# A change to a kernel

A Trainium2 kernel in raw Bass. Each change is traced through the code before it is run; then its result is given, and at the end why.

## The inputs

From the reference program:

~~~python
D_MODEL = 1024
BATCH = 1
SEQ = 512
DEPTH = 2
N_EVEN = (DEPTH + 1) // 2
N_ODD = DEPTH // 2
D_FF = 2816
MIX_WIDTH = D_MODEL
ATTN_WIDTH = MIX_WIDTH // 2
DIFF_HEADS = 4
DIFF_HEAD_DIM = ATTN_WIDTH // (2 * DIFF_HEADS)
DIFF_V_DIM = 2 * DIFF_HEAD_DIM
POOL_WIDTH = MIX_WIDTH - ATTN_WIDTH
POOL_GROUPS = 4
POOL_GROUP_DIM = POOL_WIDTH // POOL_GROUPS
POOL_WINDOWS = (2, 4, 8, 16)
EVEN_IN = 3 * ATTN_WIDTH + POOL_WIDTH
CONV_WIDTH = 3
CONV_DIM = D_MODEL
Q_BLOCK = 128
EPS = 1e-6
kernel_name = "hybrid_diffattn_pool_shortconv_macaron"
_drawn_inputs = setup_inputs
def setup_inputs(seed: int = 0) -> dict:
    key = jax.random.key(seed)
    ks = iter(jax.random.split(key, 32))
    f32 = jnp.float32
    def nrm(shape, fan_in):
        return jax.random.normal(next(ks), shape, f32) * (fan_in ** -0.5)
    def gain(shape):
        return jnp.ones(shape, f32) + 0.05 * jax.random.normal(next(ks), shape, f32)
    return {
        "x": jax.random.normal(next(ks), (BATCH, SEQ, D_MODEL), f32),
        "ffn1_norm": gain((DEPTH, D_MODEL)),
        "ffn1_w_gate": nrm((DEPTH, D_MODEL, D_FF), D_MODEL),
        "ffn1_w_up": nrm((DEPTH, D_MODEL, D_FF), D_MODEL),
        "ffn1_w_down": nrm((DEPTH, D_FF, D_MODEL), D_FF),
        "ffn2_norm": gain((DEPTH, D_MODEL)),
        "ffn2_w_gate": nrm((DEPTH, D_MODEL, D_FF), D_MODEL),
        "ffn2_w_up": nrm((DEPTH, D_MODEL, D_FF), D_MODEL),
        "ffn2_w_down": nrm((DEPTH, D_FF, D_MODEL), D_FF),
        "mix_norm": gain((DEPTH, D_MODEL)),
        "even_w_in": nrm((N_EVEN, D_MODEL, EVEN_IN), D_MODEL),
        "even_w_out": nrm((N_EVEN, MIX_WIDTH, D_MODEL), MIX_WIDTH),
        "q_gain": gain((N_EVEN, DIFF_HEAD_DIM)),
        "k_gain": gain((N_EVEN, DIFF_HEAD_DIM)),
        "subln_gain": gain((N_EVEN, DIFF_V_DIM)),
        "lambda_q1": 0.1 * jax.random.normal(next(ks), (N_EVEN, DIFF_HEAD_DIM), f32),
        "lambda_k1": 0.1 * jax.random.normal(next(ks), (N_EVEN, DIFF_HEAD_DIM), f32),
        "lambda_q2": 0.1 * jax.random.normal(next(ks), (N_EVEN, DIFF_HEAD_DIM), f32),
        "lambda_k2": 0.1 * jax.random.normal(next(ks), (N_EVEN, DIFF_HEAD_DIM), f32),
        "w_pool": nrm((N_EVEN, POOL_GROUPS, POOL_GROUP_DIM, POOL_GROUP_DIM), POOL_GROUP_DIM),
        "pool_scale": gain((N_EVEN, POOL_WIDTH)),
        "odd_w_in": nrm((N_ODD, D_MODEL, 3 * CONV_DIM), D_MODEL),
        "conv_w": nrm((N_ODD, CONV_WIDTH, CONV_DIM), CONV_WIDTH),
        "odd_w_out": nrm((N_ODD, CONV_DIM, D_MODEL), CONV_DIM),
    }
def setup_inputs(seed=0):
    import zlib
    import numpy as np
    out = dict(_drawn_inputs(seed))
    spreads = {}
    factors = {'lambda_k2': 3.644}
    for name, (base, spread) in spreads.items():
        noise = np.random.default_rng([zlib.crc32(name.encode()), seed]).standard_normal(out[name].shape)
        drawn = base * np.exp(spread * noise) if base else spread * noise
        out[name] = __import__('jax').numpy.asarray(drawn.astype(out[name].dtype))
    for name, factor in factors.items():
        out[name] = (out[name] * factor).astype(out[name].dtype)
    return out
~~~

## The kernel

This version passes the check below. Parts that the changes do not touch are left out, as marked.

~~~python
from contextlib import ExitStack
import concourse.bass as bass
from concourse import mybir
F32 = mybir.dt.float32
F32R = mybir.dt.float32r
ALU = mybir.AluOpType
ACT = mybir.ActivationFunctionType
AX_X = mybir.AxisListType.X
P = 128
D = 1024
T = 512
FF = 2816
NB = D // P
TB = T // P
FT = FF // P
HEADS = 4
HD = 64
WINDOWS = (2, 4, 8, 16)
CONV = 3
EPS = 1e-6
LAM_INIT = 0.8 - 0.6
MASKED = -1e30
RING = 4
UNIT = 8 * P
PAD = 8
DOWN_UNITS = (6, 6, 5, 5)
DOWN_FIRST = (0, 6, 12, 17)
GATE_BANKS = (0, 2)
RES_BANKS = (4, 5)
STAT_BANK = 6
SPREAD_BANK = 7
Q_BANK = U_BANK = 0
K_BANK = POOL_BANK = 1
V_BANK = 2
SCORE_BANKS = (2, 4)
OUT_BANKS = (6, 7)
WT0, Y0, V0, Q0, K0, POOLED, WPOOL = 1, 5, 13, 17, 19, 20, 21
NORM_ROWS = 6 * NB
COL_CONV = NORM_ROWS
COL_PSCALE = COL_CONV + CONV * NB
COL_QGAIN = COL_PSCALE + HEADS
COL_KGAIN, COL_SUB, N_COLS = COL_QGAIN + 1, COL_QGAIN + 2, COL_QGAIN + 3
def build(nc, x_in, ffn1_norm, ffn1_w_gate, ffn1_w_up, ffn1_w_down, ffn2_norm, ffn2_w_gate,
# ... lines 44 to 55 left out
    with ExitStack() as ctx:
        def sb(name, shape, dt=F32):
# ... lines 58 to 60 left out
        with nc.sbuf_tensor("x_tok", [P, TB, D], F32) as x_tok:
            pass
        with nc.sbuf_tensor("sq_qk", [P, 2, T], F32) as sq_qk:
# ... lines 64 to 66 left out
        gx = sb("gx", [P, NB, 2, T], F32R)
# ... lines 68 to 70 left out
        R = sb("R", [P, T])
        acc = sb("acc", [P, T])
        gbuf = sb("gbuf", [P, PAD + T])
        zbuf = sb("zbuf", [P, PAD + T])
        ubuf = sb("ubuf", [P, T])
        sqbuf = sb("sqbuf", [P, T])
        obuf = sb("obuf", [P, T])
        probs = sb("probs", [P, 2, 2, T])
        ident = sb("ident", [P, P])
# ... lines 80 to 82 left out
        rows = sb("rows", [N_COLS, P])
        cols = sb("cols", [P, N_COLS])
# ... lines 85 to 97 left out
        lam_rows = sb("lam_rows", [P, 4, HD])
        lam_prod = sb("lam_prod", [P, 2, HD])
        lam_sum = sb("lam_sum", [P, 2])
        lam_exp = sb("lam_exp", [P, 2])
        lam_pair = sb("lam_pair", [P, 2])
        sub_gain = sb("sub_gain", [P, 1])
        ps = ctx.enter_context(nc.psum_tensor("ps", [P, 8, T], F32))
# ... lines 105 to 111 stand in the diff
         v_hi, v_ready, q_hi, q_sq, q_taken, k_sq, k_taken, u_taken,
         qk_stats, qk_ms, qk_root, qk_diag, qk_spread, k_scaled, k_hi, k_ready,
# ... lines 114 to 122 stand in the diff
                "v_hi v_ready q_hi q_sq q_taken k_sq k_taken u_taken "
                "qk_stats qk_ms qk_root qk_diag qk_spread k_scaled k_hi k_ready "
# ... lines 125 to 133 stand in the diff
            return 16 * (rnd + 1) + (16 * NB if phase in ("odd_out", "ffn3") else 0)
        def units_used(rnd, slot):
# ... lines 136 to 141 stand in the diff
            return (gbuf, zbuf)[g % 2][:, PAD:]
        block = ctx.enter_context(nc.Block())
        @block.sync
        def _(sp):
            def load(rnd, slot, *parts, first=False):
                if not first:
                    sp.wait_ge(lo_done, RING * (rnd - 1) + slot + 1)
                at = 0
                for src in parts:
                    _, blocks, n = src.shape
                    sp.dma_start(raw[:, slot, at:at + blocks * n].rearrange("p (a n) -> p a n", a=blocks),
                                 src).then_inc(raw_in[slot], 16)
                    at += blocks * n
# ... lines 155 to 160 stand in the diff
                r1 = r0 + FT // 2
                def two_tiles(i, first=False):
                    for s in range(2):
                        load(r0 + i, 2 * s, columns(w_gate[layer], (2 * i + s) * P), first=first)
# ... lines 165 to 170 stand in the diff
                    for s in range(RING):
                        load(r1 + m, s, columns(w_down[layer], m * P, DOWN_FIRST[s], DOWN_UNITS[s]))
            def out_projection(name, w):
# ... lines 174 to 179 stand in the diff
            r0 = start["even"]
            for s in range(RING):
                load(r0, s, columns(even_w_in[0], 2 * T, 2 * s, 2, T))
            for n in range(3 * HEADS):
                head, kind = divmod(n, 3)
                load(r0 + 1 + n // RING, n % RING, columns(even_w_in[0], (0, T, 3 * T)[kind] + head * P))
                if n == 2:
                    sp.wait_ge(norm_ms, 2)
                    sp.dma_start(acc[:, :].rearrange("p (g d) -> p g d", g=HEADS),
                                 w_pool[0].rearrange("g c d -> c g d")).then_inc(wpool_in, 16)
# ... lines 190 to 201 left out
        def _(pool):
# ... lines 203 to 208 left out
            pool.wait_ge(consts, 6)
            pool.affine_select(out=ident[:, :], in_=ident[:, :], compare_op=ALU.not_equal, fill=1.0,
                               base=0, pattern=[[-1, P]], channel_multiplier=1).then_inc(consts, 1)
            pool.affine_select(out=mask[:, :], in_=mask[:, :], compare_op=ALU.is_ge, fill=MASKED,
                               base=0, pattern=[[-1, P]], channel_multiplier=1).then_inc(consts, 1)
            pool.wait_ge(consts, 8)
            pool.memset(halves[0:HD, 0:1], 1.0).then_inc(consts, 1)
            pool.wait_ge(consts, 9)
            pool.memset(halves[HD:P, 1:2], 1.0).then_inc(consts, 1)
            pool.wait_ge(consts, 10)
# ... lines 219 to 224 stand in the diff
                pe.matmul(dst, lhs[0], rhs[0], start=begin, stop=False)
                pe.matmul(dst, lhs[0], rhs[1], start=False, stop=False)
                return pe.matmul(dst, lhs[1], rhs[0], start=False, stop=end)
            def weight(slot, i, n=P):
                return whi[:, slot, i * n:(i + 1) * n], wlo[:, slot, i * n:(i + 1) * n]
            def gxb(k, a=0, b=T):
                return gx[:, k, 0, a:b], gx[:, k, 1, a:b]
            def hb(k, a=0, b=T, p0=0, p1=P):
                return h[p0:p1, k, 0, a:b], h[p0:p1, k, 1, a:b]
            def column_block(rnd, slot, bank, norm=None):
                pe.wait_ge(lo_done, RING * rnd + slot + 1)
                for k in range(NB):
                    if norm is not None:
                        pe.wait_ge(gx_ready, NB * norm + k + 1)
                    last = product(ps[:, bank, :], weight(slot, k), gxb(k), k == 0, k == NB - 1)
                last.then_inc(w_used, 1)
            def stats_of_norm(r):
                pe.wait_ge(sq_added, NB * (r + 1))
                for tb in range(TB):
                    last = pe.matmul(ps[:, STAT_BANK, tb:tb + 1], acc[:, tb * P:(tb + 1) * P], ones[:, 0:1],
                                     start=True, stop=True)
                last.then_inc(norm_stats, 1)
            def spread_of_norm(r):
                pe.wait_ge(norm_diag, r + 1)
                pe.matmul(ps[:, SPREAD_BANK, :], ones[:, :], obuf[:, :], start=True,
                          stop=True).then_inc(norm_spread, 1)
            def transpose_result(m, s, first=False):
# ... lines 252 to 254 left out
                for tb in range(TB):
                    last = pe.transpose(ps[:, OUT_BANKS[s], tb * P:(tb + 1) * P],
                                        fin(s)[:, tb * P:(tb + 1) * P], ident[:, :])
                last.then_inc(outT_ps, 1)
            def ffn(f):
# ... lines 260 to 262 left out
                def two_tiles(i, first=False):
                    for s in range(2):
                        new = first and s == 0
                        if not first:
                            pe.wait_ge(up_scaled, FT * f + 2 * i + s - 1)
                        column_block(r0 + i, 2 * s, GATE_BANKS[s], phase - 1 if new else None)
                        if new:
                            stats_of_norm(phase - 1)
# ... lines 271 to 295 stand in the diff
                        down_tile(2 + s, s)
                    with pe.Fori(2, NB // 2) as i:
                        for s in range(2):
                            m = 2 * i + s
                            transpose_result(m - 2, s)
# ... lines 301 to 316 stand in the diff
                for c in range(2):
                    p0, p1 = c * HD, (c + 1) * HD
                    last = product(ps[:, SCORE_BANKS[qb % 2] + c, 0:(qb + 1) * P],
                                   hb(Q0 + hd % 2, qb * P, (qb + 1) * P, p0, p1),
                                   hb(K0, 0, (qb + 1) * P, p0, p1), True, True)
                last.then_inc(scores_ready, 1)
            def transpose_weights(hd, qb):
# ... lines 324 to 326 left out
                for kb in range(qb + 1):
                    last = pe.transpose(ps[:, STAT_BANK, kb * P:(kb + 1) * P],
                                        probs[:, qb % 2, 0, kb * P:(kb + 1) * P], ident[:, :])
                last.then_inc(wt_ps, 1)
            def even_mixer():
# ... lines 332 to 346 left out
                for st in range(HEADS + 2):
# ... lines 348 to 409 left out
                    if 0 <= prev < HEADS:
# ... lines 411 to 415 left out
                        for kb in range(TB):
                            last = product(ps[:, SPREAD_BANK, kb * P:T], hb(V0 + kb, prev * P, (prev + 1) * P),
                                           hb(WT0 + kb, kb * P, T), kb == 0, kb == TB - 1)
                        last.then_inc(o_ps, 1)
                    if cur < HEADS:
                        pe.wait_ge(k_sq, cur + 1)
                        if prev < 0:
                            pe.wait_ge(norm_ready, 2)
                        for j in range(2):
                            for tb in range(TB):
                                last = pe.matmul(ps[:, STAT_BANK, 4 * tb + 2 * j:4 * tb + 2 * j + 2],
# ... lines 427 to 435 stand in the diff
                    for s in range(2):
                        if not first:
                            pe.wait_ge(group_taken, 2 * i + s - 1)
                        for q in range(RING):
                            pe.wait_ge(lo_done, RING * (r0 + 2 * i + s) + q + 1)
                            for j in range(2):
                                k = 2 * q + j
                                if first and s == 0:
                                    pe.wait_ge(gx_ready, 4 * NB + k + 1)
                                for kind in range(3):
                                    last = product(ps[:, 3 * s + kind, :], weight(q, 3 * j + kind), gxb(k),
                                                   k == 0, k == NB - 1)
                            last.then_inc(w_used, 1)
                            if first and s == 0 and q == 1:
                                stats_of_norm(4)
                        if first and s == 0:
                            spread_of_norm(4)
# ... lines 453 to 475 stand in the diff
            ffn(2)
            odd_mixer()
            ffn(3)
        @block.scalar
        def _(act):
            def round_unit(rnd, slot, blocks=NB, first=False, phase=None):
                act.wait_ge(raw_in[slot], loaded(rnd, phase))
                if not first:
                    act.wait_ge(w_used, units_used(rnd - 1, slot))
                act.activation(whi[:, slot, 0:blocks * P], raw[:, slot, 0:blocks * P],
# ... lines 486 to 496 stand in the diff
                act.wait_ge(ms_ready, count)
                act.activation(sd[:, :, 0:n], ms[:, :, 0:n], ACT.Sqrt).then_inc(done, 1)
            def ffn(f):
# ... lines 500 to 502 left out
                def activate(t):
                    act.wait_ge(gate_scaled, FT * f + t + 1)
                    act.activation(gbuf[:, PAD:], gbuf[:, PAD:], ACT.Silu).then_inc(silu_done, 1)
                    act.wait_ge(cols_ready, 1)
                    act.wait_ge(h_new, FT * f + t + 1)
# ... lines 508 to 521 stand in the diff
                round_unit(r1 - 1, 3, phase=name)
                activate(FT - 2)
                for s in range(RING):
                    round_unit(r1, s, DOWN_UNITS[s], phase=name)
                activate(FT - 1)
                def next_tile(m):
                    for s in range(RING):
                        round_unit(r1 + m + 1, s, DOWN_UNITS[s], phase=name)
                if f < 3:
                    with act.Fori(0, NB - 1) as m:
                        next_tile(m)
# ... lines 533 to 539 stand in the diff
                    store_result(NB - 2, 0)
                    store_result(NB - 1, 1)
                if f < 3:
                    blocks = 6 if f == 2 else NB
                    after = "odd" if f == 2 else None
                    round_unit(r1 + NB, 0, blocks, phase=after)
                    round_unit(r1 + NB, 1, blocks, phase=after)
                    residual(phase, NB - 1)
            def out_projection(name, phase):
                with act.Fori(0, NB // RING) as i:
# ... lines 550 to 558 stand in the diff
                              probs[:, s, 0, :].rearrange("p (b n) -> p b n", b=TB)).then_inc(stored[s], 16)
            def exps(hd, qb):
# ... lines 561 to 563 left out
                for c in range(2):
                    last = act.activation(probs[:, qb % 2, c, 0:(qb + 1) * P],
                                          ps[:, SCORE_BANKS[qb % 2] + c, 0:(qb + 1) * P], ACT.Exp,
                                          scale=qscale[:, qb, c:c + 1], bias=nbias[:, qb % 2, c:c + 1],
# ... lines 568 to 576 left out
            def even_mixer():
# ... lines 578 to 589 left out
                for st in range(HEADS + 2):
# ... lines 591 to 628 left out
                    if 0 <= prev < HEADS:
# ... lines 630 to 632 left out
                        act.activation(sqbuf[:, :], ps[:, SPREAD_BANK, :], ACT.Square).then_inc(o_sq, 1)
                    if cur < HEADS:
                        root(qk_ms, cur + 1, 4, qk_root)
                        act.wait_ge(pooled_new, cur + 1)
                        act.activation(h[:, POOLED, 0, :], pooled(cur), ACT.Copy).then_inc(pooled_hi, 1)
                out_projection("even_out", 2)
# ... lines 639 to 650 stand in the diff
                group(0, stats=True)
                with act.Fori(1, NB - 1) as g:
# ... lines 653 to 678 stand in the diff
            ffn(2)
            odd_mixer()
            ffn(3)
        @block.vector
        def _(dve):
            steps = [0]
            def then(instruction):
                steps[0] += 1
                instruction.then_inc(step, 1)
                dve.wait_ge(step, steps[0])
            def split_unit(rnd, slot, blocks=NB):
# ... lines 690 to 707 stand in the diff
            def clear_acc():
                then(dve.memset(acc[:, :], 0.0))
            def inverse_root(n, ms_done, root_done, count):
                a, b, c, d = rs[:, :, 0:n], nt[:, :, 0:n], ms[:, :, 0:n], sd[:, :, 0:n]
                dve.wait_ge(ms_done, count)
                dve.wait_ge(root_done, count)
# ... lines 714 to 733 left out
            def ffn(f):
# ... lines 735 to 737 left out
                def hidden(t, s):
# ... lines 739 to 746 left out
                    dve.tensor_tensor(ubuf[:, :], gbuf[:, PAD:], ubuf[:, :], ALU.mult).then_inc(h_new, 1)
                    dve.wait_ge(hhi_done, FT * f + t + 1)
                    dve.tensor_tensor(h[:, t, 1, :], ubuf[:, :], h[:, t, 0, :],
                                      ALU.subtract).then_inc(h_ready, 1)
                def two_tiles(i):
                    split_unit(r0 + i, 2)
                    split_unit(r0 + i, 3)
                    hidden(2 * i, 0)
                    split_unit(r0 + i + 1, 0)
# ... lines 756 to 768 stand in the diff
                split_unit(r1 - 1, 3)
                hidden(FT - 2, 0)
                for s in range(RING):
                    split_unit(r1, s, DOWN_UNITS[s])
                hidden(FT - 1, 1)
                clear_acc()
                def next_tile(m):
                    for s in range(RING):
                        split_unit(r1 + m + 1, s, DOWN_UNITS[s])
# ... lines 778 to 807 left out
            def out_projection(name, phase):
                with dve.Fori(0, NB // RING) as i:
                    for s in range(RING):
                        split_unit(start[name] + i + (s + 2) // RING, (s + 2) % RING)
                        residual(phase, RING * i + s, RES_BANKS[s % 2], 1.0, w_used,
                                 units_used(start[name] + i, s))
# ... lines 814 to 856 left out
            def even_mixer():
# ... lines 858 to 871 left out
                for st in range(HEADS + 2):
# ... lines 873 to 937 left out
                    if cur < HEADS:
# ... lines 939 to 946 left out
                        for c in range(2):
                            last = diagonal(sq_qk[:, c, :], rs[:, :, 2 + c:3 + c])
                        last.then_inc(qk_diag, 1)
# ... lines 950 to 953 left out
                dve.wait_ge(y_ready, HEADS)
                clear_acc()
# ... lines 956 to 965 stand in the diff
                    if stats:
                        norm_rows(4)
                    dve.wait_ge(w_used, units_used(r0 + g, RING - 1))
                    dve.tensor_tensor(gbuf[:, PAD:], ps[:, 3 * s + 1, :], R[:, :], ALU.mult)
                    dve.tensor_tensor(ubuf[:, :], ps[:, 3 * s + 2, :], R[:, :], ALU.mult).then_inc(conv_step, 1)
                    dve.tensor_tensor(obuf[:, :], ps[:, 3 * s, :], R[:, :], ALU.mult).then_inc(group_taken, 1)
# ... lines 972 to 977 stand in the diff
                        if j == 0:
                            dve.tensor_scalar(sqbuf[:, :], shifted, tap, None, ALU.mult).then_inc(conv_step, 1)
                        else:
                            dve.scalar_tensor_tensor(sqbuf[:, :], shifted, tap, sqbuf[:, :], ALU.mult,
                                                     ALU.add).then_inc(conv_step, 1)
                        dve.wait_ge(conv_step, 5 * g + 3 + j)
                    dve.tensor_tensor(obuf[:, :], obuf[:, :], sqbuf[:, :], ALU.mult).then_inc(conv_new, 1)
# ... lines 985 to 1016 stand in the diff
            ffn(2)
            odd_mixer()
            ffn(3)
_INS = ["x", "ffn1_norm", "ffn1_w_gate", "ffn1_w_up", "ffn1_w_down", "ffn2_norm", "ffn2_w_gate", "ffn2_w_up",
        "ffn2_w_down", "mix_norm", "even_w_in", "even_w_out", "q_gain", "k_gain", "subln_gain", "lambda_q1",
        "lambda_k1", "lambda_q2", "lambda_k2", "w_pool", "pool_scale", "odd_w_in", "conv_w", "odd_w_out"]
_OUT = ((1, T, D), "float32")
# ... lines 1024 to 1035 left out
    shape, dtype = _OUT
# ... lines 1037 to 1040 left out
~~~

## The check

Each version is built for the chip and then run in the instruction-level simulator with its race detector on. The run must end, and the outputs must be finite and agree with the reference within bounds. A version can fail by a data race, a semaphore race, a deadlock, NaN or inf, wrong values, a read of memory that it has not written, or a refusal by the build. The simulator fills memory that was never written with NaN and refuses most reads of bytes that still belong to an earlier tile. The race detector takes semaphore waits and drains, with what follows from them, as order. Queue order serves between TensorE's matmuls and transposes, except in the row-tile case below; on another engine it does not order a compute instruction's write after an earlier compute instruction's read, whatever the distance. It also counts as data races, when nothing orders them, two engines on one PSUM bank and 32-partition quadrant, reads included; two matmuls from different row tiles of one tiling mode into one bank and quadrant; and two Pool instructions in which different Q7 cores both read or both write the same 16 partitions, the cores being counted from each operand's start partition. A wait on an engine's compute instruction covers its earlier compute instructions. Most reads of SBUF or PSUM bytes last written under another tensor's name are refused, padding included.

## Change 1, to the kernel above

~~~diff
--- before.py
+++ after.py
@@ -105,7 +105,7 @@
         raw_in = [sem(f"raw_in{i}") for i in range(RING)]
         x_loaded = [sem(f"x_loaded{i}") for i in range(TB)]
         stored = [sem(f"stored{i}") for i in range(2)]
-        (params_in, lam_in, wpool_in, consts, cols_ps, cols_ready, lam_sum_ready, lam_exp_ready,
+        (first_gains_in, params_in, lam_in, wpool_in, consts, cols_ps, cols_ready, lam_sum_ready, lam_exp_ready,
          hi_done, lo_done, w_used, xT_ps, x_new, xhi_done, sq_done, sq_added, gx_ready,
          norm_stats, norm_ms, norm_root, norm_diag, norm_spread, norm_ready,
          gate_scaled, up_scaled, silu_done, h_new, hhi_done, h_ready,
@@ -114,9 +114,9 @@
          scores_ready, bias_ready, exp_done, w_ready, wt_ps, wt_hi, wt_ready,
          o_ps, o_sq, o_taken, o_stats, o_ms, o_root, o_diag, o_spread, o_scaled, y_hi, y_ready,
          wpool_hi, wpool_ready, pooled_new, pooled_hi, pooled_ready, pool_ps, pool_hi, pool_ready,
-         group_taken, conv_step, conv_new, conv_hi, conv_ready, fin_ready, outT_ps, outT_copied, step) = [
+         group_taken, acc_zero, conv_step, conv_new, conv_hi, conv_ready, fin_ready, outT_ps, outT_copied, step) = [
             sem(name) for name in (
-                "params_in lam_in wpool_in consts cols_ps cols_ready lam_sum_ready lam_exp_ready "
+                "first_gains_in params_in lam_in wpool_in consts cols_ps cols_ready lam_sum_ready lam_exp_ready "
                 "hi_done lo_done w_used xT_ps x_new xhi_done sq_done sq_added gx_ready "
                 "norm_stats norm_ms norm_root norm_diag norm_spread norm_ready "
                 "gate_scaled up_scaled silu_done h_new hhi_done h_ready "
@@ -125,9 +125,10 @@
                 "scores_ready bias_ready exp_done w_ready wt_ps wt_hi wt_ready "
                 "o_ps o_sq o_taken o_stats o_ms o_root o_diag o_spread o_scaled y_hi y_ready "
                 "wpool_hi wpool_ready pooled_new pooled_hi pooled_ready pool_ps pool_hi pool_ready "
-                "group_taken conv_step conv_new conv_hi conv_ready fin_ready outT_ps outT_copied step").split()]
+                "group_taken acc_zero conv_step conv_new conv_hi conv_ready fin_ready outT_ps outT_copied step").split()]
+        FIRST_SPLITS = ((), (0,), (1,), (2,), (), (3,), (), ())
         N_CONSTS = 11
-        N_PARAMS = 11
+        N_PARAMS = 10
         def loaded(rnd, phase):
             if phase == "odd":
                 return 32 * (rnd + 1) + -16 * start["odd"]
@@ -136,6 +137,8 @@
             return RING * rnd + slot + 1
         def spread_cols(src):
             return src.unsqueeze(2).to_broadcast([P, TB, P])
+        def first_squares(m):
+            return (sqbuf, obuf)[m % 2]
         def fin(s):
             return (sqbuf, obuf)[s]
         def pooled(g):
@@ -155,6 +158,20 @@
             def columns(w, col, first_block=0, blocks=NB, width=P):
                 return w.rearrange("(c p) n -> p c n", p=P)[:, first_block:first_block + blocks,
                                                             bass.ds(col, width)]
+            def row_load(row, src, loads):
+                sp.dma_start(rows[row:row + src.shape[0], :], src).then_inc(loads, 16)
+            def parameters():
+                for r, src in ((1, mix_norm[0]), (2, ffn2_norm[0]), (3, ffn1_norm[1]), (4, mix_norm[1]),
+                               (5, ffn2_norm[1])):
+                    row_load(NB * r, src.rearrange("(c p) -> c p", p=P), params_in)
+                row_load(COL_CONV, conv_w[0].rearrange("j (c p) -> (j c) p", p=P), params_in)
+                row_load(COL_PSCALE, pool_scale[0].rearrange("(c p) -> c p", p=P), params_in)
+                for row, src in ((COL_QGAIN, q_gain), (COL_KGAIN, k_gain)):
+                    sp.dma_start(rows[row:row + 1, :].rearrange("a (c p) -> a c p", c=2),
+                                 src.unsqueeze(1).to_broadcast([1, 2, HD])).then_inc(params_in, 16)
+                row_load(COL_SUB, subln_gain, params_in)
+                for j, src in enumerate((lambda_q1, lambda_q2, lambda_k1, lambda_k2)):
+                    sp.dma_start(lam_rows[:, j, :], src.to_broadcast([P, HD])).then_inc(lam_in, 16)
             def ffn(f):
                 w_gate, w_up, w_down, layer, _ = FFNS[f]
                 r0 = start[f"ffn{f}"]
@@ -165,6 +182,7 @@
                         load(r0 + i, 2 * s + 1, columns(w_up[layer], (2 * i + s) * P), first=first)
                 if f == 0:
                     two_tiles(0, first=True)
+                    parameters()
                 with sp.Fori(1 if f == 0 else 0, FT // 2) as i:
                     two_tiles(i)
                 with sp.Fori(0, NB) as m:
@@ -174,6 +192,7 @@
                 with sp.Fori(0, NB // RING) as i:
                     for s in range(RING):
                         load(start[name] + i, s, columns(w, (RING * i + s) * P))
+            row_load(0, ffn1_norm[0].rearrange("(c p) -> c p", p=P), first_gains_in)
             for tb in range(TB):
                 sp.dma_start(x_tok[:, tb, :], x_in[0, tb * P:(tb + 1) * P, :]).then_inc(x_loaded[tb], 16)
             ffn(0)
@@ -219,6 +238,12 @@
             for t in range(max(WINDOWS)):
                 last = pool.memset(counts[:, t:t + 1], 1.0 / (t + 1))
             last.then_inc(consts, 1)
+            pool.memset(acc[:, :], 0.0).then_inc(acc_zero, 1)
+            pool.wait_ge(acc_zero, 1)
+            for m in range(NB):
+                pool.wait_ge(sq_done, m + 1)
+                pool.tensor_tensor(acc[:, :], acc[:, :], first_squares(m)[:, :], ALU.add).then_inc(sq_added, 1)
+                pool.wait_ge(sq_added, m + 1)
         @block.tensor
         def _(pe):
             def product(dst, lhs, rhs, begin, end):
@@ -271,25 +296,54 @@
                         column_block(r0 + i, 2 * s + 1, GATE_BANKS[s] + 1)
                         if new:
                             spread_of_norm(phase - 1)
-                def down_tile(m, s):
+                def first_tiles():
+                    for part in range(2):
+                        for n in range(RING):
+                            if part == 0:
+                                pe.wait_ge(lo_done, n + 1)
+                            for k in range(part * NB // 2, (part + 1) * NB // 2):
+                                if n == 0:
+                                    pe.wait_ge(gx_ready, k + 1)
+                                last = product(ps[:, n, :], weight(n, k), gxb(k), k == 0, k == NB - 1)
+                            if part == 1:
+                                last.then_inc(w_used, 1)
+                            if part == 1 and n == 0:
+                                pe.wait_ge(consts, N_CONSTS)
+                                pe.wait_ge(params_in, 16 * N_PARAMS)
+                                pe.transpose(ps[:, SPREAD_BANK, 0:N_COLS], rows[:, :],
+                                             ident[0:N_COLS, 0:N_COLS]).then_inc(cols_ps, 1)
+                                stats_of_norm(0)
+                            if part == 1 and n == 1:
+                                pe.wait_ge(cols_ready, 2)
+                                spread_of_norm(0)
+                def down_tile(m, s, first=False):
                     for q in range(RING):
                         pe.wait_ge(lo_done, RING * (r1 + m) + q + 1)
                         for j in range(DOWN_UNITS[q]):
                             k = DOWN_FIRST[q] + j
+                            if first and k == FT - 1:
+                                pe.wait_ge(h_ready, FT * (f + 1))
                             last = product(ps[:, RES_BANKS[s], :], weight(q, j), hb(k), k == 0, k == FT - 1)
                         last.then_inc(w_used, 1)
-                two_tiles(0, first=True)
+                if f == 0:
+                    first_tiles()
+                else:
+                    two_tiles(0, first=True)
                 with pe.Fori(1, FT // 2) as i:
                     two_tiles(i)
-                pe.wait_ge(h_ready, FT * (f + 1))
+                pe.wait_ge(h_ready, FT * (f + 1) - 1)
                 if f < 3:
-                    with pe.Fori(0, NB // 2) as i:
+                    pe.wait_ge(x_new, NB * phase - 1)
+                    down_tile(0, 0, first=True)
+                    pe.wait_ge(x_new, NB * phase)
+                    down_tile(1, 1)
+                    with pe.Fori(1, NB // 2) as i:
                         for s in range(2):
                             m = 2 * i + s
                             pe.wait_ge(x_new, NB * phase + m - 1)
                             down_tile(m, s)
                 else:
-                    down_tile(0, 0)
+                    down_tile(0, 0, first=True)
                     down_tile(1, 1)
                     for s in range(2):
                         transpose_result(s, s, first=True)
@@ -301,16 +355,24 @@
                             down_tile(m, s)
                     transpose_result(NB - 2, 0)
                     transpose_result(NB - 1, 1)
-            def out_projection(name, phase, blocks):
+            def out_projection(name, phase, blocks, last_ready, count):
                 r0 = start[name]
-                with pe.Fori(0, NB // RING) as i:
-                    for s in range(RING):
-                        pe.wait_ge(x_new, NB * phase + RING * i + s - 1)
-                        pe.wait_ge(lo_done, RING * (r0 + i) + s + 1)
-                        for j, k in enumerate(blocks):
-                            last = product(ps[:, RES_BANKS[s % 2], :], weight(s, k), hb(Y0 + k),
-                                           j == 0, j == NB - 1)
-                        last.then_inc(w_used, 1)
+                def part(m, js):
+                    for j in js:
+                        last = product(ps[:, RES_BANKS[m % 2], :], weight(m % RING, blocks[j]),
+                                       hb(Y0 + blocks[j]), j == 0, j == NB - 1)
+                    return last
+                for m in range(NB):
+                    pe.wait_ge(x_new, NB * phase + m - 1)
+                    pe.wait_ge(lo_done, RING * r0 + m + 1)
+                    if m < 2:
+                        part(m, range(NB - 1))
+                    else:
+                        part(m, range(NB)).then_inc(w_used, 1)
+                    if m == 1:
+                        pe.wait_ge(last_ready, count)
+                        part(0, [NB - 1]).then_inc(w_used, 1)
+                        part(1, [NB - 1]).then_inc(w_used, 1)
             def scores(hd, qb):
                 if 4 * hd + qb >= 2:
                     pe.wait_ge(exp_done, 4 * hd + qb - 1)
@@ -427,9 +489,9 @@
                                                  sq_qk[:, j, tb * P:(tb + 1) * P], halves[:, :],
                                                  start=True, stop=True)
                         last.then_inc(qk_stats, 1)
-                pe.wait_ge(y_ready, HEADS)
                 pe.wait_ge(pool_ready, HEADS)
-                out_projection("even_out", 2, range(NB))
+                pe.wait_ge(y_ready, HEADS - 1)
+                out_projection("even_out", 2, [*range(HEADS, NB), *range(HEADS)], y_ready, HEADS)
             def odd_mixer():
                 r0 = start["odd"]
                 def two_groups(i, first=False):
@@ -453,23 +515,20 @@
                 two_groups(0, True)
                 with pe.Fori(1, NB // 2) as i:
                     two_groups(i)
-                pe.wait_ge(conv_ready, NB)
-                out_projection("odd_out", 5, range(NB))
-            pe.wait_ge(consts, N_CONSTS)
+                pe.wait_ge(conv_ready, NB - 1)
+                out_projection("odd_out", 5, range(NB), conv_ready, NB)
+            pe.wait_ge(consts, 8)
+            pe.wait_ge(first_gains_in, 16)
+            pe.transpose(ps[:, SPREAD_BANK, 0:NB], rows[0:NB, :], ident[0:NB, 0:NB]).then_inc(cols_ps, 1)
             for tb in range(TB):
                 pe.wait_ge(x_loaded[tb], 16)
-            for m in range(NB):
-                if m >= 2:
-                    pe.wait_ge(x_new, m - 1)
-                for tb in range(TB):
-                    last = pe.transpose(ps[:, RES_BANKS[m % 2], tb * P:(tb + 1) * P],
-                                        x_tok[:, tb, m * P:(m + 1) * P], ident[:, :])
-                last.then_inc(xT_ps, 1)
-                if m == 0:
-                    pe.wait_ge(params_in, 16 * N_PARAMS)
-                    pe.transpose(ps[:, STAT_BANK, 0:N_COLS], rows[:, :],
-                                 ident[0:N_COLS, 0:N_COLS]).then_inc(cols_ps, 1)
-            pe.wait_ge(cols_ready, 1)
+                for m in range(NB):
+                    if tb == 0 and m == SPREAD_BANK:
+                        pe.wait_ge(cols_ready, 1)
+                    tile = pe.transpose(ps[:, m, tb * P:(tb + 1) * P], x_tok[:, tb, m * P:(m + 1) * P],
+                                        ident[:, :])
+                    if tb == TB - 1:
+                        tile.then_inc(xT_ps, 1)
             ffn(0)
             even_mixer()
             ffn(1)
@@ -486,11 +545,11 @@
                                ACT.Copy).then_inc(hi_done, 1)
             def residual(phase, m):
                 g = NB * phase + m
-                act.wait_ge(cols_ready, 1)
+                act.wait_ge(cols_ready, 2)
                 act.wait_ge(x_new, g + 1)
                 act.activation(gx[:, m, 0, :], x[:, m, :], ACT.Copy,
                                scale=cols[:, bass.ds(g, 1)]).then_inc(xhi_done, 1)
-                act.wait_ge(cols_ready, 1)
+                act.wait_ge(cols_ready, 2)
                 act.wait_ge(sq_added, g)
                 act.activation(sqbuf[:, :], x[:, m, :], ACT.Square).then_inc(sq_done, 1)
             def root(ms_ready, count, n, done):
@@ -508,14 +567,18 @@
                     act.activation(h[:, t, 0, :], ubuf[:, :], ACT.Copy).then_inc(hhi_done, 1)
                 name = f"ffn{f}"
                 def two_tiles(i, first=False):
-                    round_unit(r0 + i, 2, first=first, phase=name)
-                    round_unit(r0 + i, 3, first=first, phase=name)
+                    if not first:
+                        round_unit(r0 + i, 2, phase=name)
+                        round_unit(r0 + i, 3, phase=name)
                     activate(2 * i)
                     round_unit(r0 + i + 1, 0, phase=name)
                     round_unit(r0 + i + 1, 1, phase=name)
                     activate(2 * i + 1)
                 root(norm_ms, phase, 1, norm_root)
                 two_tiles(0, first=f == 0)
+                if f == 0:
+                    act.wait_ge(lam_sum_ready, 1)
+                    act.activation(lam_exp[:, :], lam_sum[:, :], ACT.Exp).then_inc(lam_exp_ready, 1)
                 with act.Fori(1, FT // 2 - 1) as i:
                     two_tiles(i)
                 round_unit(r1 - 1, 2, phase=name)
@@ -533,7 +596,10 @@
                         residual(phase, m)
                 else:
                     next_tile(0)
-                    with act.Fori(0, NB // 2 - 1) as i:
+                    for s in range(2):
+                        next_tile(s + 1)
+                        store_result(s, s, first=True)
+                    with act.Fori(1, NB // 2 - 1) as i:
                         for s in range(2):
                             next_tile(2 * i + s + 1)
                             store_result(2 * i + s, s)
@@ -550,9 +616,10 @@
                     for s in range(RING):
                         round_unit(start[name] + i + (s + 2) // RING, (s + 2) % RING, phase=name)
                         residual(phase, RING * i + s)
-            def store_result(m, s):
+            def store_result(m, s, first=False):
                 act.wait_ge(outT_ps, m + 1)
-                act.wait_ge(stored[s], 8 * m - 8 * s)
+                if not first:
+                    act.wait_ge(stored[s], 8 * m - 8 * s)
                 act.activation(probs[:, s, 0, :], ps[:, OUT_BANKS[s], :], ACT.Copy).then_inc(outT_copied, 1)
                 act.wait_ge(outT_copied, m + 1)
                 act.dma_start(out[0].rearrange("(b p) d -> p b d", p=P)[:, :, bass.ds(m * P, P)],
@@ -639,12 +706,12 @@
             def odd_mixer():
                 r0 = start["odd"]
                 def group(g, next_blocks=6, stats=False, following="odd"):
-                    round_unit(r0 + g, 2, 6, phase="odd")
-                    round_unit(r0 + g, 3, 6, phase="odd")
                     if stats:
+                        round_unit(r0, 2, 6, phase="odd")
+                        round_unit(r0, 3, 6, phase="odd")
                         root(norm_ms, 5, 1, norm_root)
-                    round_unit(r0 + g + 1, 0, next_blocks, phase=following)
-                    round_unit(r0 + g + 1, 1, next_blocks, phase=following)
+                    for slot in range(RING if following == "odd" else 2):
+                        round_unit(r0 + g + 1, slot, next_blocks, phase=following)
                     act.wait_ge(cols_ready, 1)
                     act.wait_ge(conv_new, g + 1)
                     act.activation(h[:, Y0 + g, 0, :], obuf[:, :], ACT.Copy).then_inc(conv_hi, 1)
@@ -653,26 +720,15 @@
                     group(g)
                 group(NB - 1, next_blocks=NB, following="odd_out")
                 out_projection("odd_out", 5)
-            def row_load(row, n, src):
-                act.dma_start(rows[row:row + n, :], src).then_inc(params_in, 16)
-            for r, src in enumerate((ffn1_norm[0], mix_norm[0], ffn2_norm[0], ffn1_norm[1], mix_norm[1],
-                                     ffn2_norm[1])):
-                row_load(NB * r, NB, src.rearrange("(c p) -> c p", p=P))
-            row_load(COL_CONV, CONV * NB, conv_w[0].rearrange("j (c p) -> (j c) p", p=P))
-            row_load(COL_PSCALE, HEADS, pool_scale[0].rearrange("(c p) -> c p", p=P))
-            for row, src in ((COL_QGAIN, q_gain), (COL_KGAIN, k_gain)):
-                act.dma_start(rows[row:row + 1, :].rearrange("a (c p) -> a c p", c=2),
-                               src.unsqueeze(1).to_broadcast([1, 2, HD])).then_inc(params_in, 16)
-            row_load(COL_SUB, 1, subln_gain)
-            for j, src in enumerate((lambda_q1, lambda_q2, lambda_k1, lambda_k2)):
-                act.dma_start(lam_rows[:, j, :], src.to_broadcast([P, HD])).then_inc(lam_in, 16)
             act.wait_ge(cols_ready, 1)
-            with act.Fori(0, NB) as m:
-                residual(0, m)
-            round_unit(0, 0, first=True)
-            round_unit(0, 1, first=True)
-            act.wait_ge(lam_sum_ready, 1)
-            act.activation(lam_exp[:, :], lam_sum[:, :], ACT.Exp).then_inc(lam_exp_ready, 1)
+            for m in range(NB):
+                act.wait_ge(x_new, m + 1)
+                act.activation(gx[:, m, 0, :], x[:, m, :], ACT.Copy, scale=cols[:, m:m + 1]).then_inc(xhi_done, 1)
+                for slot in FIRST_SPLITS[m]:
+                    round_unit(0, slot, first=True)
+                if m >= 2:
+                    act.wait_ge(sq_added, m - 1)
+                act.activation(first_squares(m)[:, :], x[:, m, :], ACT.Square).then_inc(sq_done, 1)
             ffn(0)
             even_mixer()
             ffn(1)
@@ -690,18 +746,18 @@
                 dve.wait_ge(hi_done, RING * rnd + slot + 1)
                 dve.tensor_tensor(wlo[:, slot, 0:blocks * P], raw[:, slot, 0:blocks * P],
                                   whi[:, slot, 0:blocks * P], ALU.subtract).then_inc(lo_done, 1)
-            def residual(phase, m, bank, coefficient, ready, count):
+            def rest_of_gx(phase, m):
                 g = NB * phase + m
-                dve.wait_ge(ready, count)
-                if phase == 0:
-                    dve.tensor_copy(x[:, m, :], ps[:, bank, :]).then_inc(x_new, 1)
-                else:
-                    dve.scalar_tensor_tensor(x[:, m, :], ps[:, bank, :], coefficient, x[:, m, :],
-                                             ALU.mult, ALU.add).then_inc(x_new, 1)
                 dve.wait_ge(xhi_done, g + 1)
                 dve.wait_ge(x_new, g + 1)
                 dve.scalar_tensor_tensor(gx[:, m, 1, :], x[:, m, :], cols[:, bass.ds(g, 1)],
                                          gx[:, m, 0, :], ALU.mult, ALU.subtract).then_inc(gx_ready, 1)
+            def residual(phase, m, bank, coefficient, ready, count):
+                g = NB * phase + m
+                dve.wait_ge(ready, count)
+                dve.scalar_tensor_tensor(x[:, m, :], ps[:, bank, :], coefficient, x[:, m, :],
+                                         ALU.mult, ALU.add).then_inc(x_new, 1)
+                rest_of_gx(phase, m)
                 dve.wait_ge(sq_done, g + 1)
                 dve.wait_ge(sq_added, g)
                 dve.tensor_tensor(acc[:, :], acc[:, :], sqbuf[:, :], ALU.add).then_inc(sq_added, 1)
@@ -756,13 +812,23 @@
                     split_unit(r0 + i + 1, 1)
                     hidden(2 * i + 1, 1)
                 norm_factors(phase - 1)
-                split_unit(r0, 2)
-                split_unit(r0, 3)
+                if f:
+                    split_unit(r0, 2)
+                    split_unit(r0, 3)
                 norm_rows(phase - 1)
                 hidden(0, 0)
                 split_unit(r0 + 1, 0)
                 split_unit(r0 + 1, 1)
                 hidden(1, 1)
+                if f == 0:
+                    dve.wait_ge(lam_in, 4 * 16)
+                    then(dve.tensor_tensor(lam_prod[:, :, :], lam_rows[:, 0:2, :], lam_rows[:, 2:4, :],
+                                           ALU.mult))
+                    dve.reduce_sum(lam_sum[:, :], lam_prod[:, :, :], AX_X).then_inc(lam_sum_ready, 1)
+                    dve.memset(lam_pair[:, 0:1], 1.0)
+                    dve.wait_ge(lam_exp_ready, 1)
+                    then(dve.tensor_tensor(lam_pair[:, 1:2], lam_exp[:, 1:2], lam_exp[:, 0:1], ALU.subtract))
+                    then(dve.tensor_scalar(lam_pair[:, 1:2], lam_pair[:, 1:2], -LAM_INIT, None, ALU.add))
                 with dve.Fori(1, FT // 2 - 1) as i:
                     two_tiles(i)
                 split_unit(r1 - 1, 2)
@@ -956,10 +1022,10 @@
                 out_projection("even_out", 2)
             def odd_mixer():
                 r0 = start["odd"]
-                def group(g, s, next_blocks=6, stats=False):
-                    split_unit(r0 + g, 2, 6)
-                    split_unit(r0 + g, 3, 6)
+                def group(g, s, next_blocks=6, stats=False, more=True):
                     if stats:
+                        split_unit(r0, 2, 6)
+                        split_unit(r0, 3, 6)
                         norm_factors(4)
                     split_unit(r0 + g + 1, 0, next_blocks)
                     split_unit(r0 + g + 1, 1, next_blocks)
@@ -972,6 +1038,8 @@
                     dve.wait_ge(conv_step, 5 * g + 1)
                     dve.tensor_tensor(zbuf[:, PAD:], gbuf[:, PAD:], ubuf[:, :], ALU.mult).then_inc(conv_step, 1)
                     dve.wait_ge(conv_step, 5 * g + 2)
+                    if more:
+                        split_unit(r0 + g + 1, 2, 6)
                     for j in range(CONV):
                         shifted = zbuf[:, PAD - (CONV - 1 - j):PAD - (CONV - 1 - j) + T]
                         tap = cols[:, bass.ds(g + (COL_CONV + NB * j), 1)]
@@ -985,32 +1053,31 @@
                     dve.wait_ge(conv_hi, g + 1)
                     dve.tensor_tensor(h[:, Y0 + g, 1, :], obuf[:, :], h[:, Y0 + g, 0, :],
                                       ALU.subtract).then_inc(conv_ready, 1)
+                    if more:
+                        split_unit(r0 + g + 1, 3, 6)
                 group(0, 0, stats=True)
                 group(1, 1)
                 with dve.Fori(1, NB // 2 - 1) as i:
                     group(2 * i, 0)
                     group(2 * i + 1, 1)
                 group(NB - 2, 0)
-                group(NB - 1, 1, next_blocks=NB)
+                group(NB - 1, 1, next_blocks=NB, more=False)
                 clear_acc()
                 out_projection("odd_out", 5)
-            clear_acc()
             dve.wait_ge(cols_ps, 1)
-            dve.tensor_copy(cols[:, :], ps[:, STAT_BANK, 0:N_COLS]).then_inc(cols_ready, 1)
-            dve.wait_ge(cols_ready, 1)
-            then(dve.tensor_scalar(sub_gain[:, :], cols[:, COL_SUB:COL_SUB + 1], 1.0 - LAM_INIT, None, ALU.mult))
-            with dve.Fori(0, NB // 2) as i:
-                for s in range(2):
-                    residual(0, 2 * i + s, RES_BANKS[s], None, xT_ps, 2 * i + s + 1)
-            split_unit(0, 0)
-            split_unit(0, 1)
-            dve.wait_ge(lam_in, 4 * 16)
-            then(dve.tensor_tensor(lam_prod[:, :, :], lam_rows[:, 0:2, :], lam_rows[:, 2:4, :], ALU.mult))
-            dve.reduce_sum(lam_sum[:, :], lam_prod[:, :, :], AX_X).then_inc(lam_sum_ready, 1)
-            dve.memset(lam_pair[:, 0:1], 1.0)
-            dve.wait_ge(lam_exp_ready, 1)
-            then(dve.tensor_tensor(lam_pair[:, 1:2], lam_exp[:, 1:2], lam_exp[:, 0:1], ALU.subtract))
-            then(dve.tensor_scalar(lam_pair[:, 1:2], lam_pair[:, 1:2], -LAM_INIT, None, ALU.add))
+            dve.tensor_copy(cols[:, 0:NB], ps[:, SPREAD_BANK, 0:NB]).then_inc(cols_ready, 1)
+            for m in range(NB):
+                dve.wait_ge(xT_ps, m + 1)
+                dve.tensor_copy(x[:, m, :], ps[:, m, :]).then_inc(x_new, 1)
+                if m:
+                    rest_of_gx(0, m - 1)
+                for slot in FIRST_SPLITS[m]:
+                    split_unit(0, slot)
+            rest_of_gx(0, NB - 1)
+            dve.wait_ge(cols_ps, 2)
+            dve.tensor_copy(cols[:, NB:N_COLS], ps[:, SPREAD_BANK, NB:N_COLS]).then_inc(cols_ready, 1)
+            dve.wait_ge(cols_ready, 2)
+            dve.tensor_scalar(sub_gain[:, :], cols[:, COL_SUB:COL_SUB + 1], 1.0 - LAM_INIT, None, ALU.mult)
             ffn(0)
             even_mixer()
             ffn(1)
~~~

### Trace

1. The hunks in order.
 - Semaphores `first_gains_in` and `acc_zero` are new. `N_PARAMS` goes from 11 to 10, `FIRST_SPLITS` and `first_squares` appear.
 - SP takes over the parameter loads into `rows` and `lam_rows`.
 - Pool zeroes `acc` and sums the first eight squares.
 - PE gains `first_tiles`, a late wait inside `down_tile`, and an unrolled `out_projection` with a late last block. The x transposes use banks 0 to 7.
 - ACT and DVE reorder start-up, the lambda work, the first stores and the odd-mixer splits.

2. Parameters. There are five norm loads, one conv, one pool scale, q and k gains, and one sub gain, so 10 increments of 16 = `16 * N_PARAMS`. `rows[0:8]` waits on `first_gains_in` alone. Four lambda loads give 64 = `4 * 16`. SP issues them after first loads that have no wait. The counts agree.

3. Start-up PSUM. The 8-row transpose goes to bank 7 and DVE copies it, giving `cols_ready` 1. At tb=0, m=7, PE does `pe.wait_ge(cols_ready, 1)` before overwriting that bank. `xT_ps` rises only at tb=3, so DVE reads bank m once it is complete. `ident` needs `consts` 7, and PE waits for 8. `consts` 11 is waited for before `ones` is used.

4. Does `first_tiles` overwrite an unread bank? At n=0, k=0 it waits `gx_ready` 1, which follows the copy of bank 0. By k=3 it has `gx_ready` 4, issued by DVE after copying bank 4, so banks 1 to 3 are free. Banks 6 and 7 are touched after `gx_ready` 8, issued after the last copy. `spread_of_norm(0)` waits `cols_ready` 2, so DVE's second copy from bank 7 into `cols` is over. Each of banks 0 to 3 holds one open group, and k=4..7 continues it without a new start.

5. Start-up cycle? At m=1 ACT waits `x_new` 2, writes gx, rounds slot 0 and squares. DVE at m=1 has already incremented `x_new`, then needs `xhi_done` 1 from ACT m=0, then `hi_done` 1. At m=5 slot 3 is handled alike, and at m=7 no split is due. Nothing waits backwards.

6. Squares. At m=2 ACT rewrites `sqbuf` after `sq_added` 1, Pool's read of it. At m=7 it waits for 6, the read of square 5 from `obuf`. Pool's accumulation waits on its own `sq_added` between adds, so its cores are ordered too. The operands are SBUF float32, legal for Pool. DVE next writes `acc` after `norm_stats`, which follows `sq_added` 8.

7. Lambda. DVE raises `lam_sum_ready` after `hidden(1, 1)`. ACT waits for it after `activate(1)`, whose needs `hidden(1, 1)` supplies. DVE then waits `lam_exp_ready`. No cycle forms. `sub_gain` loses its own wait, but later `then` waits on DVE cover it before the even mixer.

8. `down_tile(0, 0, first=True)` starts at `h_ready` = 22(f+1)-1 and waits for 22(f+1) at k=21. While tile 21 is unfinished DVE reads gate banks 2 and 3, and PE writes bank 4. These are distinct. For f=0 the `x_new` waits are 7, 8, then 9 for m=2, the old sequence. In the stores, the removed wait for m=s had threshold 0.

9. Even `out_projection`. The order is blocks 4..7, 0..3, each weight index matching its h index. `pool_ready` 4 and `y_ready` 3 cover the first seven, and `y_ready` 4 the last. Banks 4 and 5 were last score banks, whose `exps` precede the weight transposes PE has already waited for. Which h slots the pool groups write is in lines left out.

10. Odd `out_projection`: are banks 4 and 5 free there? Groups write `ps[:, 3 * s + kind, :]`. Group 7 has s=1, hence banks 3, 4 and 5. `RES_BANKS = (4, 5)`, so the projection reuses two of them. The old gate was `conv_ready` 8, which DVE raises after its reads for group 7. The new gate is `pe.wait_ge(conv_ready, NB - 1)`, 7, raised by group 6.

11. Other waits before the first write of bank 4. `x_new` at 5*8-1 = 39 is already met. `lo_done` at RING*r0+1 comes from `split_unit(r0 + g + 1, 0, next_blocks)` in DVE's group 7, which precedes the PSUM reads there. The m=1 unit is split right after it, also before the reads. The `group_taken` waits inside `two_groups` reach 2*3+1-1 = 6 for group 7, protecting only group 5's banks.

12. Following the last group: PE raises `w_used` for unit q=3 of group 7. DVE, waiting on `w_used`, begins `gbuf = ps[:, 4, :] * R`, then `ubuf = ps[:, 5, :] * R`. PE, with `conv_ready` at 7 and both splits done, goes straight to `part(0, range(7))`, whose first product has start=True on bank 4, then `part(1, ...)` on bank 5. Its wait for `conv_ready` 8 comes only after both parts. Nothing orders DVE's reads before these writes. The Trainium skill's PSUM page says engines must be kept apart per bank and quadrant, as the hardware does not arbitrate.

13. The odd splits otherwise hold. Group 0 splits slots 2 and 3 itself, group 3 prepares all four slots of group 4, and group 7 prepares slots 0 and 1 only. ACT rounds in the same order after the matching `w_used`.

14. The start-up and even-mixer changes close on the printed waits. The expected failure is the unordered TensorE write of banks 4 and 5 against VectorE's group-7 reads. It is a race and a bank conflict, and the detector should report it before any output comparison.

Verdict before the run: it fails with a data race (chance of passing: 4 in 100).

### Result

The version failed with a data race.

~~~text
PsumBankConflict: PSUM bank conflict (core 0): DVE READ(ps) and the earlier PE WRITE(ps) both use PSUM bank 4, partitions 0-31, and nothing orders them: the earlier instruction is PE instruction #6222 and engine DVE is only synchronized with PE instructions through #6219.
Prior Instruction I-3779 :  PE Matmult out=[dt.float32@ps_set+2048:[[4096, 128], [1, 512]]] in=[dt.float32r@h_set+5120:[[22528, 128], [1, 512]], dt.float32r@wlo_set:[[4096, 128], [1, 128]]] start_tensor_calc=False stop_tensor_calc=False tile_size=(128, 128) tile_position=(0, 0) 
Current Instruction I-8317 : DVE TensorTensor wait:S[w_used]>=284 out=[dt.float32@gbuf_set+8:[[520, 128], [1, 512]]] in=[dt.float32@ps_set+2048:[[4096, 128], [1, 512]], dt.float32@R_set:[[512, 128], [1, 512]]] op=AluOpType.mult 
  Fi
~~~

## Trying a fix

Steps 10 and 12 found this fault. PE #6222 is the third matmul after #6219, the `wlo` product on block Y0 in bank 4. DVE's read there waits only for `w_used` 284, group 7's last unit. PE needs `group_taken` 8 before `part(0, ...)`; `conv_ready` 7 stays for h.

~~~diff
--- before.py
+++ after.py
@@ -517,4 +517,5 @@
                     two_groups(i)
                 pe.wait_ge(conv_ready, NB - 1)
+                pe.wait_ge(group_taken, NB)
                 out_projection("odd_out", 5, range(NB), conv_ready, NB)
             pe.wait_ge(consts, 8)
~~~

`group_taken` rises once per group, on DVE's third PSUM read, and covers the two reads before it. Count 8 therefore frees banks 4 and 5, while `conv_ready` 8 still guards only the last block. DVE reaches that read from `w_used` 284, which PE has already raised, and from splits of units that ACT rounds without the projection, so no cycle appears. The remaining risk is a fault in the final FFN or its stores, which the stopped run had not reached. Chance of passing: 91 in 100.

The patched version passed the check.

The run confirms that the added wait closes the PSUM conflict; it tested the start-up and even-mixer hunks only together, and nothing was run on a chip. The patch cures the fault, giving up the overlap with group 7's reads. The wait for `conv_ready` 8 precedes all of tiles 2 to 7 as well as the last block of tiles 0 and 1. By the printed code a wait for `conv_step` 36, which DVE raises before the bank 3 read, would also free banks 4 and 5; it was not run.

## Why change 1 failed

The deciding rule, in the message and in the Trainium skill's PSUM page, is that two engines on one bank and quadrant must be ordered. Before the change, the full `conv_ready` count protected group 7's reads as well as the data in h. The page says the hardware raises `PSUM_COLLISION` and colliding reads return wrong data, so an overlap would harm a chip; group 7's values could also be overwritten first (not run).

The trace in hindsight. The cause was reached. Step 10 found it, and the deciding steps 11 and 12 hold: no other wait stands between, and the exposed read is the one that the message prints. Step 9 rests partly on left-out lines for the h slots and for the exp waits; the patched version leaves the even projection unchanged and passes, which settles that doubt for the simulator only. Step 14's claim that the even-mixer changes close on the printed waits was therefore too strong. The start-up doubts of steps 3 to 7 and the late wait of step 8 are settled likewise. The trace named no second fault, and the run showed none.

To carry over. When a change lets a matmul phase start before the last consumer count, list the PSUM banks that the last producer group still has unread and compare them, by bank and quadrant, with what the new phase writes before it waits for those reads; the removed wait may have guarded those reads as well as the data.
